# Re-slotting of the last adaLN weight tiles and re-timing of the second-group mLSTM scaling and norm work around the first expert gathers

A Trainium2 kernel in raw Bass, reviewed for correctness before it was run.

## The reference

~~~python
import math
import jax, jax.numpy as jnp
from jax import lax
import numpy as np
D_MODEL = 1024
BATCH = 1
SEQ = 256
DEPTH = 2
N_A_LAYERS = DEPTH // 2
N_B_LAYERS = DEPTH - N_A_LAYERS
EPS = 1e-6
N_ADA = 6
MLSTM_HEADS = 4
MLSTM_QK_DIM = D_MODEL // (2 * MLSTM_HEADS)
MLSTM_V_DIM = D_MODEL // MLSTM_HEADS
MLSTM_CHUNK = 64
GATE_SOFTCAP = 15.0
MLSTM_QK_W = MLSTM_HEADS * MLSTM_QK_DIM
MLSTM_V_W = MLSTM_HEADS * MLSTM_V_DIM
MLSTM_PROJ = 2 * MLSTM_QK_W + MLSTM_V_W + D_MODEL + 2 * MLSTM_HEADS
FOX_HEADS = 8
FOX_HEAD_DIM = D_MODEL // FOX_HEADS
Q_BLOCK = 128
PEER_HEADS = 8
PEER_KEYS = 128
PEER_EXPERTS = PEER_KEYS * PEER_KEYS
PEER_QUERY_DIM = 256
PEER_HALF = PEER_QUERY_DIM // 2
PEER_TOPK = 16
PEER_TOKEN_CHUNK = 128
kernel_name = "yoco_mlstm_fox_peer_adaln"
F32 = jnp.float32
def _ada_rmsnorm(x, gain, shift, scale):
    xf = x.astype(F32)
    xf = xf * lax.rsqrt(jnp.mean(xf * xf, axis=-1, keepdims=True) + EPS) * gain.astype(F32)
    return (xf * (1.0 + scale[:, None, :]) + shift[:, None, :]).astype(x.dtype)
def _head_rms(t, gain):
    tf = t.astype(F32)
    tf = tf * lax.rsqrt(jnp.mean(tf * tf, axis=-1, keepdims=True) + EPS) * gain.astype(F32)
    return tf.astype(t.dtype)
def _softcap(z):
    return GATE_SOFTCAP * jnp.tanh(z / GATE_SOFTCAP)
def _mlstm_chunk_step(carry, inp):
    C, n, m = carry
    q, k, v, ig, lf = inp
    L = q.shape[2]
    causal = jnp.tril(jnp.ones((L, L), dtype=bool))
    b = jnp.cumsum(lf, axis=-1)
    d_log = jnp.where(causal, b[..., :, None] - b[..., None, :] + ig[..., None, :], -jnp.inf)
    inter = b + m[..., None]
    m_t = jnp.maximum(inter, jnp.max(d_log, axis=-1))
    w = jnp.exp(d_log - m_t[..., None])
    a_inter = jnp.exp(inter - m_t)
    s = jnp.einsum('bhtd,bhsd->bhts', q, k) * w
    num = a_inter[..., None] * jnp.einsum('bhtd,bhde->bhte', q, C) + jnp.einsum('bhts,bhse->bhte', s, v)
    den = a_inter * jnp.einsum('bhtd,bhd->bht', q, n) + jnp.sum(s, axis=-1)
    h = num / jnp.maximum(jnp.abs(den), jnp.exp(-m_t))[..., None]
    b_last = b[..., -1]
    g = b_last[..., None] - b + ig
    m_new = jnp.maximum(b_last + m, jnp.max(g, axis=-1))
    w_s = jnp.exp(g - m_new[..., None])
    decay = jnp.exp(b_last + m - m_new)
    C_new = decay[..., None, None] * C + jnp.einsum('bhs,bhsd,bhse->bhde', w_s, k, v)
    n_new = decay[..., None] * n + jnp.einsum('bhs,bhsd->bhd', w_s, k)
    return (C_new, n_new, m_new), h
def _mlstm(xn, w_in, b_i, b_f, h_gain, w_out):
    B, S, _ = xn.shape
    H, DQK, DV, L = MLSTM_HEADS, MLSTM_QK_DIM, MLSTM_V_DIM, MLSTM_CHUNK
    NC = S // L
    p = xn @ w_in
    o1 = MLSTM_QK_W
    o2 = o1 + MLSTM_QK_W
    o3 = o2 + MLSTM_V_W
    o4 = o3 + D_MODEL
    o5 = o4 + H
    q = p[..., :o1].reshape(B, S, H, DQK).astype(F32) * (DQK ** -0.5)
    k = p[..., o1:o2].reshape(B, S, H, DQK).astype(F32)
    v = p[..., o2:o3].reshape(B, S, H, DV).astype(F32)
    o_gate = jax.nn.sigmoid(p[..., o3:o4])
    ig = _softcap(p[..., o4:o5].astype(F32) + b_i.astype(F32))
    lf = jax.nn.log_sigmoid(_softcap(p[..., o5:].astype(F32) + b_f.astype(F32)))
    def to_chunks(t):
        return t.reshape(B, NC, L, H, t.shape[-1]).transpose(1, 0, 3, 2, 4)
    def gate_chunks(t):
        return t.reshape(B, NC, L, H).transpose(1, 0, 3, 2)
    init = (jnp.zeros((B, H, DQK, DV), F32), jnp.zeros((B, H, DQK), F32), jnp.zeros((B, H), F32))
    _, h = lax.scan(_mlstm_chunk_step, init,
                    (to_chunks(q), to_chunks(k), to_chunks(v), gate_chunks(ig), gate_chunks(lf)))
    h = h.transpose(1, 0, 3, 2, 4).reshape(B, S, H, DV)
    h = _head_rms(h, h_gain.reshape(H, DV)).reshape(B, S, D_MODEL).astype(xn.dtype)
    return (o_gate * h) @ w_out
def _shared_kv(x, cs, ada_w, ada_b, norm_g, w_kv, b_f, k_gain):
    B, S, _ = x.shape
    mod = cs @ ada_w.astype(F32) + ada_b.astype(F32)
    sh, sc = jnp.split(mod, 2, axis=-1)
    xn = _ada_rmsnorm(x, norm_g, sh, sc)
    p = xn @ w_kv
    k = _head_rms(p[..., :D_MODEL].reshape(B, S, FOX_HEADS, FOX_HEAD_DIM), k_gain)
    v = p[..., D_MODEL:2 * D_MODEL].reshape(B, S, FOX_HEADS, FOX_HEAD_DIM)
    log_f = jax.nn.log_sigmoid(p[..., 2 * D_MODEL:].astype(F32) + b_f.astype(F32))
    f_cum = jnp.cumsum(log_f, axis=1).transpose(0, 2, 1)
    return k.transpose(0, 2, 1, 3), v.transpose(0, 2, 1, 3), f_cum
def _fox(xn, w_qo, q_gain, w_out, k, v, f_cum):
    B, S, _ = xn.shape
    p = xn @ w_qo
    q = _head_rms(p[..., :D_MODEL].reshape(B, S, FOX_HEADS, FOX_HEAD_DIM), q_gain).transpose(0, 2, 1, 3)
    o_gate = jax.nn.sigmoid(p[..., D_MODEL:])
    scale = FOX_HEAD_DIM ** -0.5
    outs = []
    for blk in range(S // Q_BLOCK):
        lo, hi = blk * Q_BLOCK, (blk + 1) * Q_BLOCK
        logits = jnp.einsum('bhqd,bhkd->bhqk', q[:, :, lo:hi], k[:, :, :hi]).astype(F32) * scale
        logits = logits + f_cum[:, :, lo:hi, None] - f_cum[:, :, None, :hi]
        mask = jnp.arange(hi)[None, :] <= jnp.arange(lo, hi)[:, None]
        probs = jax.nn.softmax(jnp.where(mask, logits, -jnp.inf), axis=-1)
        outs.append(jnp.einsum('bhqk,bhkd->bhqd', probs.astype(v.dtype), v[:, :, :hi]))
    att = jnp.concatenate(outs, axis=2).transpose(0, 2, 1, 3).reshape(B, S, D_MODEL)
    return (o_gate * att) @ w_out
def _peer(xn, wq, subkeys, u, v):
    B, S, D = xn.shape
    tokens = xn.reshape(B * S // PEER_TOKEN_CHUNK, PEER_TOKEN_CHUNK, D)
    K = PEER_TOPK
    def chunk(xc):
        T = xc.shape[0]
        q = (xc @ wq).reshape(T, PEER_HEADS, 2, PEER_HALF)
        s = jnp.einsum('thpd,pkd->thpk', q, subkeys).astype(F32)
        s_top, i_top = lax.top_k(s, K)
        cand_s = (s_top[:, :, 0, :, None] + s_top[:, :, 1, None, :]).reshape(T, PEER_HEADS, K * K)
        cand_i = (i_top[:, :, 0, :, None] * PEER_KEYS + i_top[:, :, 1, None, :]).reshape(T, PEER_HEADS, K * K)
        best_s, pos = lax.top_k(cand_s, K)
        idx = jnp.take_along_axis(cand_i, pos, axis=-1)
        gate = jax.nn.softmax(best_s, axis=-1)
        u_sel = jnp.take(u, idx, axis=0)
        act = jax.nn.gelu(jnp.einsum('thkd,td->thk', u_sel, xc).astype(F32), approximate=False)
        v_sel = jnp.take(v, idx, axis=0)
        return jnp.einsum('thk,thkd->td', (gate * act).astype(v.dtype), v_sel)
    return lax.map(chunk, tokens).reshape(B, S, D)
def setup_inputs(seed: int = 0) -> dict:
    key = jax.random.key(seed)
    ks = jax.random.split(key, 26)
    D = D_MODEL
    s = D ** -0.5
    def nrm(k, shape, scale):
        return jax.random.normal(k, shape, F32) * scale
    def gain(k, shape):
        return 1.0 + 0.02 * jax.random.normal(k, shape, F32)
    return {
        "x": nrm(ks[0], (BATCH, SEQ, D), 1.0),
        "c": nrm(ks[1], (BATCH, D), 1.0),
        "ada_w": nrm(ks[2], (DEPTH, D, N_ADA * D), s),
        "ada_b": nrm(ks[3], (DEPTH, N_ADA * D), 0.02),
        "mix_norm": gain(ks[4], (DEPTH, D)),
        "ffn_norm": gain(ks[5], (DEPTH, D)),
        "a_w_in": nrm(ks[6], (N_A_LAYERS, D, MLSTM_PROJ), s),
        "a_b_i": nrm(ks[7], (N_A_LAYERS, MLSTM_HEADS), 0.1),
        "a_b_f": 3.0 + 3.0 * jax.random.uniform(ks[8], (N_A_LAYERS, MLSTM_HEADS), F32),
        "a_h_norm": gain(ks[9], (N_A_LAYERS, D)),
        "a_w_out": nrm(ks[10], (N_A_LAYERS, D, D), s),
        "kv_ada_w": nrm(ks[11], (D, 2 * D), s),
        "kv_ada_b": nrm(ks[12], (2 * D,), 0.02),
        "kv_norm": gain(ks[13], (D,)),
        "kv_w": nrm(ks[14], (D, 2 * D + FOX_HEADS), s),
        "kv_b_f": 2.0 + 0.5 * jax.random.normal(ks[15], (FOX_HEADS,), F32),
        "kv_k_norm": gain(ks[16], (FOX_HEAD_DIM,)),
        "b_w_qo": nrm(ks[17], (N_B_LAYERS, D, 2 * D), s),
        "b_q_norm": gain(ks[18], (N_B_LAYERS, FOX_HEAD_DIM)),
        "b_w_out": nrm(ks[19], (N_B_LAYERS, D, D), s),
        "peer_wq": nrm(ks[20], (DEPTH, D, PEER_HEADS * PEER_QUERY_DIM), s),
        "peer_subkeys": nrm(ks[21], (DEPTH, 2, PEER_KEYS, PEER_HALF), PEER_HALF ** -0.5),
        "peer_u": nrm(ks[22], (DEPTH, PEER_EXPERTS, D), s),
        "peer_v": nrm(ks[23], (DEPTH, PEER_EXPERTS, D), PEER_HEADS ** -0.5),
    }
def reference(x, c, ada_w, ada_b, mix_norm, ffn_norm, a_w_in, a_b_i, a_b_f, a_h_norm, a_w_out,
              kv_ada_w, kv_ada_b, kv_norm, kv_w, kv_b_f, kv_k_norm, b_w_qo, b_q_norm, b_w_out,
              peer_wq, peer_subkeys, peer_u, peer_v):
    cs = jax.nn.silu(c.astype(F32))
    k_sh = v_sh = f_cum = None
    for l in range(DEPTH):
        mod = cs @ ada_w[l].astype(F32) + ada_b[l].astype(F32)
        sh1, sc1, g1, sh2, sc2, g2 = jnp.split(mod, N_ADA, axis=-1)
        xn = _ada_rmsnorm(x, mix_norm[l], sh1, sc1)
        if l < N_A_LAYERS:
            y = _mlstm(xn, a_w_in[l], a_b_i[l], a_b_f[l], a_h_norm[l], a_w_out[l])
        else:
            j = l - N_A_LAYERS
            y = _fox(xn, b_w_qo[j], b_q_norm[j], b_w_out[j], k_sh, v_sh, f_cum)
        x = x + (g1[:, None, :] * y.astype(F32)).astype(x.dtype)
        xn = _ada_rmsnorm(x, ffn_norm[l], sh2, sc2)
        y = _peer(xn, peer_wq[l], peer_subkeys[l], peer_u[l], peer_v[l])
        x = x + (g2[:, None, :] * y.astype(F32)).astype(x.dtype)
        if l == N_A_LAYERS - 1:
            k_sh, v_sh, f_cum = _shared_kv(x, cs, kv_ada_w, kv_ada_b, kv_norm, kv_w, kv_b_f, kv_k_norm)
    return x
_drawn_inputs = setup_inputs
def setup_inputs(seed=0):
    import zlib
    import numpy as np
    out = dict(_drawn_inputs(seed))
    spreads = {}
    factors = {'a_b_i': 8.0,
     'a_h_norm': 3.208,
     'kv_ada_b': 4.393,
     'kv_norm': 6.573,
     'kv_k_norm': 7.718,
     'b_q_norm': 8.0}
    for name, (base, spread) in spreads.items():
        noise = np.random.default_rng([zlib.crc32(name.encode()), seed]).standard_normal(out[name].shape)
        drawn = base * np.exp(spread * noise) if base else spread * noise
        out[name] = __import__('jax').numpy.asarray(drawn.astype(out[name].dtype))
    for name, factor in factors.items():
        out[name] = (out[name] * factor).astype(out[name].dtype)
    return out
~~~

## The kernel before

This version passed the check below.

Parts that the change does not touch are left out, as marked.

~~~python
from contextlib import ExitStack
import concourse.bass as bass
from concourse import mybir
F32 = mybir.dt.float32
F32R = mybir.dt.float32r
U32 = mybir.dt.uint32
ALU = mybir.AluOpType
ACT = mybir.ActivationFunctionType
AX = mybir.AxisListType
P = 128
D = 1024
DC = D // P
T = 256
G = T // P
EPS = 1e-6
NEG = -1e30
LOWEST = -3.0e38
N_ADA = 6
ML_H = 4
ML_DK = D // (2 * ML_H)
ML_DV = D // ML_H
CAP = 15.0
FX_H = 8
FX_D = D // FX_H
PR_H = 8
PR_KEYS = 128
PR_EXPERTS = PR_KEYS * PR_KEYS
PR_K = 16
PR_ROWS = 2 * PR_H
SEL = PR_H * PR_K
WCOLS = 512
MODS = 2 * N_ADA * DC + 2 * DC
def mod_col(layer, what):
    return (layer * N_ADA + what) * DC
SH1, SC1, G1, SH2, SC2, G2 = range(N_ADA)
KV_SH = 2 * N_ADA * DC
KV_SC = KV_SH + DC
MIX_NORM, FFN_NORM, KV_NORM, H_NORM, K_NORM, Q_NORM = 0, 2 * DC, 4 * DC, 5 * DC, 6 * DC, 6 * DC + 1
GAINS = 6 * DC + 2
# ... lines 40 to 45 left out
class Chip:
    def __init__(self, nc, ctx):
        self.nc = nc
        sb = lambda name, shape, dt=F32: ctx.enter_context(nc.sbuf_tensor(name, shape, dt))
# ... lines 50 to 57 left out
        self.pair = [ctx.enter_context(nc.psum_tensor(f"pair{k}", [P, 1024], F32)) for k in range(4)]
        self.bank = [self.pair[k // 2][:, (k % 2) * 512:(k % 2 + 1) * 512] for k in range(8)]
class Phase:
# ... lines 61 to 68 left out
    def sb(self, name, shape, dt=F32):
        return self.ctx.enter_context(self.nc.sbuf_tensor(f"{self.tag}_{name}", shape, dt))
    def sem(self, name):
        self.sems.append(self.nc.alloc_semaphore(f"{self.tag}_{name}"))
# ... lines 73 to 77 left out
VECTOR = "vector"
FEATURES = "features"
GROUP = "group"
# ... lines 81 to 131 left out
class AdaSum:
# ... lines 133 to 139 left out
    def load(self, eng, first, count):
        for n in range(first, first + count):
            m, k = divmod(n, DC)
            w, col, _ = self.mats[m]
            if self.before[n] is not None:
                eng.wait_ge(self.added, self.before[n] + 1)
            eng.dma_start(self.slots[self.slot_of[n]], w.rearrange("(p k) n -> p k n", k=DC)[:, k, col:col + D]
                          ).then_inc(self.loaded[self.slot_of[n]], 16)
    def add(self, eng, first, count):
        for n in range(first, first + count):
# ... lines 150 to 154 left out
            if k == 0 and m not in self.begun:
                eng.tensor_scalar(acc, src, factor, None, ALU.mult).then_inc(self.added, 1)
            else:
                eng.wait_ge(self.added, n)
                eng.scalar_tensor_tensor(out=acc, in0=src, scalar=factor, in1=acc, op0=ALU.mult, op1=ALU.add
                                         ).then_inc(self.added, 1)
class Behind:
    def __init__(self, pieces, shift):
        self.pieces, self.shift = pieces, shift
        self.at = next(pieces) + shift
    def upto(self, at):
        while self.at is not None and self.at <= at:
            tile = next(self.pieces, "end")
# ... lines 168 to 185 left out
def network(nc, chip, a, out):
    U_SLOTS = 8
    V_SLOTS = 10
    LAG, FIRST_LAG = 12, 17
    def lag(m):
        return (10 if m < G else max(LAG, FIRST_LAG - m // 2)) - max(0, m - (N - 48)) // 8
    BATCH = 4
    DIAGS = 16
    LAYERS = 2
    GROUPS = LAYERS * G
    N = GROUPS * SEL
    PAIRS = PR_H // 2
    PER = 2 * PR_K
    BLOCKS = GROUPS * PAIRS
    EDGES = list(range(0, PER, 2 * BATCH)) + list(range(PER, N + 1, BATCH))
    NEAR_AT = 48
    ACT_SHIFT, DVE_SHIFT, POOL_SHIFT = 8, 14, 14 + U_SLOTS
    EARLY = tuple(range(5, 44, 3))
    LATE = (N - 6, N - 4, N - 3)
    ON_DVE = EARLY + LATE
    EARLY_AT = {n: n + lag(n) + 1 for n in EARLY}
# ... lines 207 to 212 left out
    GATES = 2 * qk_cols + v_cols + D
    F_ROW = 32
    GATE_ROWS = F_ROW + ML_H
    with ExitStack() as ctx:
# ... lines 217 to 227 left out
        spare = ph.sb("spare", [P, 4 * T])
        x_tok = ph.sb("x_tok", [P, D])
        cols = ph.sb("cols", [P, 4 * N])
        row_ffn, row_mix = ph.sb("row_ffn", [P, D]), ph.sb("row_mix", [P, D])
# ... lines 232 to 234 left out
        weight_slots = [part.rearrange("p (c n) -> p c n", c=DC) for part in (
            u_all[:, 0:4 * D], v_all[:, 0:4 * D], v_all[:, 4 * D:8 * D], ph.sb("w0", [P, 4 * D])[:, :],
            ph.sb("w1", [P, 4 * D])[:, :])]
        o_cols = 2 * qk_cols + v_cols
# ... lines 239 to 247 left out
            blocks[f"wq{n}"] = (a["peer_wq"][0], n * WCOLS, GROUP, 4 - n % 2)
        for n in range(8):
            blocks[f"vec{n}"] = (a["ada_w"][1], G1 * D + n * WCOLS, VECTOR, 4 - n % 2)
        CHAIN = ("K0", "K1", "Q0", "Q1", "V0", "V1", "O0", "O1", "OUT0", "OUT1", "WQ0", "WQ1", "WQ2", "WQ3")
        source = [(wk, 0), (wk, 1), (wq, 0), (wq, 1), (wk, 2), (wk, 3), (wq, 2), (wq, 3), (a["b_w_out"][0], 0),
                  (a["b_w_out"][0], 1)] + [(a["peer_wq"][1], n) for n in range(4)]
        for g in range(G):
            for n, name in enumerate(CHAIN):
                blocks[f"{name}/{g}"] = (source[n][0], source[n][1] * WCOLS, GROUP, 4 - n % 2)
        FIRST = [(0, 0), (0, 1), (1, 0), (1, 1), (0, 2), (0, 3), (1, 2), (1, 3)]
        order = [("k", 0), ("k", 1), ("q", 0), ("q", 1), ("v0", 0), ("v0", 1), ("v1", 0), ("o0", 0), ("o1", 0),
                 ("out0", 0), ("out1", 0), ("wq0", 0), ("v1", 1), ("o1", 1), ("o0b", 1), ("wq1", 0), ("out0b", 1),
                 ("out1", 1)] + [(f"wq{j}", g) for g, j in FIRST[2:]]
        order += [(f"vec{n}", 0) for n in range(8)] + [(f"{name}/{g}", 0) for g in range(G) for name in CHAIN]
        pj = Project(ph, weight_slots, blocks, order)
        VECTORS = 8
        gate_in, gate_zero = ph.sem("gate_in"), ph.sem("gate_zero")
        so = [v_all[:, (8 + g) * D:(9 + g) * D] for g in range(G)]
        ada_slots = [src[:, n * D:(n + 1) * D] for src in (u_all, v_all) for n in range(8)] + so + [x_tok[:, :]]
        SO1_SLOT, TOK_SLOT = 17, 18
        ada_late = [(6, 7, 4, 5, SO1_SLOT, TOK_SLOT)[n % 6] for n in range(48, 72)]
        ada_late += [(6, 7, 4, 5, SO1_SLOT)[n % 5] for n in range(8)]
        TOK_FIRST, TOK_LAST = 48 + ada_late.index(TOK_SLOT), 71 - ada_late[23::-1].index(TOK_SLOT)
        ada = AdaSum(ph, chip, [(a["ada_w"][0], 0, sc0[:, 0:D]), (a["ada_w"][0], D, sc0[:, D:2 * D]),
                                (a["ada_w"][0], 2 * D, cols[:, 0:D]), (a["ada_w"][0], 3 * D, cols[:, D:2 * D]),
                                (a["ada_w"][0], 4 * D, sc0[:, 0:D]), (a["ada_w"][0], 5 * D, sc0[:, D:2 * D]),
                                (a["ada_w"][1], D, row_ffn[:, :]), (a["ada_w"][1], 0, B[:, :]),
                                (a["kv_ada_w"], 0, flat[:, 0:D]), (a["kv_ada_w"], D, flat[:, D:2 * D])],
                     ada_slots, [n if n < 16 else (4, 5, 6, 7, 16, 17)[(n - 16) % 6] for n in range(48)] + ada_late, {2: gate_in})
        ADA = 80
        mq = flat[:, 0:D].rearrange("p (h t) -> p h t", h=ML_H)
        mk = flat[:, D:2 * D].rearrange("p (h t) -> p h t", h=ML_H)
        mv = v[:, :, :].rearrange("p g (h d) -> p g h d", h=ML_H)
        pw = [spare[:, 0:512], diags[:, 0:512], diags[:, 512:1024]]
        ti, tf, soft, Bs = (E[0:ML_H, n * T:(n + 1) * T] for n in range(4))
        ai, M, em = (F[0:ML_H, n * T:(n + 1) * T] for n in range(3))
        sk = x_tok[:, 0:512].rearrange("p (r d) -> p r d", r=2 * LAYERS)
        vecb, vecg = x_tok[0:MODS, 512:512 + P], x_tok[0:GAINS, 640:640 + P]
        xT = work[:, 2 * D:4 * D].rearrange("p (g c t) -> p g c t", g=G, c=DC)
        dot, act, w = (cols[:, n * N:(n + 1) * N] for n in range(3))
# ... lines 288 to 366 left out
        NORM = {(0, 0, 1): 0, (0, 1, 1): 1, (0, 0, 2): 2, (0, 1, 2): 3,
                (1, 0, 1): 4, (1, 0, 2): 5, (1, 1, 1): 6, (1, 1, 2): 7}
        RANK = {(0, g, j): r for r, (g, j) in enumerate(FIRST)}
        RANK.update({(1, g, j): 8 + 4 * g + j for g in range(G) for j in range(4)})
        QUERY_AT = {2: 6, 3: 9, 4: 12, 5: 16, 6: 21, 7: 26}
        ROW_AT, VEC_AT, VEC_EVERY = 46, 52, 8
        VEC_END = VEC_AT + VEC_EVERY * (VECTORS - 1) + 3
        def slower(tiles):
            return tiles * 7 // 5
        START = [SEL * (g + 1) for g in range(G)]
        BATCHES = [2, 4]
        WIDTH = [P, 2 * P]
        before = [0, BATCHES[0]]
        END = [39, 46]
        WQ_EVERY = 5
        AUX = bank[7]
# ... lines 383 to 392 left out
        def _(eng):
# ... lines 394 to 403 left out
            eng.dma_start(cols[0:1, 0:D], a["ada_b"][0:1, G1 * D:(G1 + 1) * D]).then_inc(gate_in, 16)
            eng.wait_ge(ada.added, 10)
            pj.load(eng, "k")
            eng.wait_ge(ada.added, 12)
            pj.load(eng, "q")
            eng.wait_ge(ada.added, 16)
            for name in ("v0", "v1", "o0", "o1", "out0", "out1", "wq0"):
                pj.load(eng, name)
            eng.dma_start(wf[:, :, :], wk.rearrange("(c p) n -> p c n", p=P)[:, :, 2 * D:2 * D + FX_H]
                          ).then_inc(f_in, 16)
            eng.wait_ge(ada.added, 62)
            for name in ["o0b", "wq1", "out0b"] + wide:
                pj.load(eng, name)
# ... lines 417 to 427 left out
        def _(eng):
# ... lines 429 to 444 left out
                              pattern=[[-1, P]], channel_multiplier=1).then_inc(const_done, 1)
            def norm_root(i):
                eng.wait_ge(mean_done, i + 1)
                rsqrt(eng, chip, ss[:, i:i + 1], [P, 1]).then_inc(root_done, 1)
            def mlstm_root(g):
                eng.wait_ge(hmean, g + 1)
                rsqrt(eng, chip, rr[:, g, :], [P, ML_H]).then_inc(hroot, 1)
            eng.wait_ge(const_done, 1)
            norm_root(0)
            norm_root(1)
            ada.load(eng, 16, TOK_FIRST - 16)
            eng.wait_ge(sk_ps, 1)
            ada.load(eng, TOK_FIRST, 55 - TOK_FIRST)
            mlstm_root(0)
            ada.load(eng, 55, 11)
            norm_root(2)
            ada.load(eng, 66, 14)
            def roots():
                yield 2 - POOL_SHIFT
                mlstm_root(1)
                yield 22 - POOL_SHIFT
                norm_root(3)
                for g in range(G):
                    s = START[g]
                    yield s + slower(4)
                    norm_root(NORM[1, g, 1])
                    yield s + slower(14)
                    eng.wait_ge(hmean_done, 2 * g + 1)
                    rsqrt(eng, chip, hss[:, :], [P, FX_H]).then_inc(hroot_done, 1)
                    yield s + slower(18)
                    eng.wait_ge(hmean_done, 2 * g + 2)
                    rsqrt(eng, chip, hss[:, :], [P, FX_H]).then_inc(hroot_done, 1)
                    yield s + slower(END[g]) + slower(9)
                    norm_root(NORM[1, g, 2])
            def gather(rows, n, slot, landed):
                i, k = divmod(n, PER)
                eng.indirect_dma_start(slot, None, rows,
                                       bass.IndirectOffsetOnAxis(ap=idx[:, i, k:k + 1], axis=0)).then_inc(landed, 16)
            behind = Behind(roots(), POOL_SHIFT)
            eng.wait_ge(pj.done, pj.through("o1", 1))
            m = 0
            for n in range(N + LAG):
                if n < N:
                    if n == 0:
                        eng.wait_ge(idx_first, 1)
                    elif n == PR_K or n % PER == 0:
                        eng.wait_ge(idx_done, n // PER + 1)
                    if n >= U_SLOTS:
                        eng.wait_ge(dot_done, n - U_SLOTS + 1)
                    if n == 4:
                        eng.wait_ge(ada.added, ADA)
                    behind.upto(n)
                    gather(u_rows, n, ub[n % U_SLOTS], u_in[n % U_SLOTS])
                while m < N and m + lag(m) <= n:
                    if m == 0:
                        eng.wait_ge(y_ready, G)
                    if m == G:
                        eng.wait_ge(pj.done, pj.through("out1", 1))
                    if m - V_SLOTS in EARLY:
                        eng.wait_ge(early_added, EARLY.index(m - V_SLOTS) + 1)
                    elif m >= V_SLOTS:
                        eng.wait_ge(summed, on_pe(m - V_SLOTS + 1))
                    gather(v_rows, m, vb[m % V_SLOTS], v_in[m % V_SLOTS])
                    m += 1
        @block.tensor
        def _(eng):
            def turn(dst, src):
                for c in range(DC):
                    mm = eng.transpose(dst[:, c * P:(c + 1) * P], src[:, c * P:(c + 1) * P], chip.ident[:, :])
                return mm
            def column_sums(src, first, count, to):
                for j in range(count):
                    mm = eng.matmul(to[:, j:j + 1], src[:, (first + j) * P:(first + j + 1) * P], chip.ones[:, 0:1],
                                    start=True, stop=True)
                mm.then_inc(ada_ps, 1)
            eng.wait_ge(ident_done, 1)
            eng.wait_ge(const_done, 2)
            eng.wait_ge(rows_in, 16 * 8)
            eng.transpose(AUX[:, 128:128 + MODS], vecb, chip.ident[0:MODS, 0:MODS])
            eng.transpose(AUX[:, 256:256 + GAINS], vecg, chip.ident[0:GAINS, 0:GAINS]).then_inc(vec_turned, 1)
            eng.wait_ge(sk_in, 16)
            for n in range(2 * LAYERS):
                mm = eng.transpose(bank[6][:, n * P:(n + 1) * P], sk[:, n, :], chip.ident[:, :])
            mm.then_inc(sk_ps, 1)
            for g in range(G):
                eng.wait_ge(xs_done, g + 1)
                turn(pair[g], (A, B)[g]).then_inc(x_turned, 1)
            eng.wait_ge(ada.added, DC)
            eng.wait_ge(vec_read, 2)
            column_sums(sc0, 0, DC, AUX[:, 0:DC])
            eng.wait_ge(ada.added, 2 * DC)
            column_sums(sc0, DC, DC, AUX[:, DC:2 * DC])
            eng.wait_ge(xT_done, G)
            eng.wait_ge(wg_in, 32)
# ... lines 539 to 569 left out
            def sums(g, dst):
# ... lines 571 to 576 left out
                if g == 1:
                    eng.wait_ge(mod_ready, 2)
                    eng.wait_ge(ada.added, 8 * DC)
                    column_sums(B, 0, DC, AUX[:, 4 * DC:5 * DC])
                for h in range(ML_H):
# ... lines 582 to 592 left out
            pj.whole(eng, "o1", 0, bank[6], C)
            eng.wait_ge(ada.added, 4 * DC)
            for half in range(2):
                mm = eng.matmul(pair[1][:, half * 512:(half + 1) * 512], chip.ones[:, :], cols[:, half * 512:(half + 1) * 512],
# ... lines 597 to 607 left out
            column_sums(cols, DC, DC, AUX[:, 2 * DC:3 * DC])
            eng.wait_ge(ada.added, 5 * DC)
            column_sums(sc0, 0, DC, AUX[:, 3 * DC:4 * DC])
            eng.wait_ge(sd_done, 3)
            pj.part(eng, "v1", 1, bank[0], Dw, 0)
            eng.wait_ge(xs_done, 3)
            turn(pair[2], A).then_inc(x_turned, 1)
            def query(r, name, src, half):
                if r >= 2 and half == 0:
                    eng.wait_ge(q_copied, r - 1)
# ... lines 618 to 665 left out
            eng.wait_ge(sc_done, 2)
            eng.wait_ge(ada.added, 6 * DC)
            column_sums(sc0, DC, DC, bank[5][:, 0:DC])
            def first_queries():
# ... lines 670 to 694 left out
            def vectors():
# ... lines 696 to 698 left out
                yield ROW_AT + 2
                eng.wait_ge(ada.added, ADA)
                column_sums(row_ffn, 0, DC, bank[6][:, 4 * VECTORS:4 * VECTORS + DC])
                yield ROW_AT + 3
# ... lines 703 to 887 left out
        def _(eng):
# ... lines 889 to 898 left out
            for dst, src, at, n in vectors_in:
                eng.dma_start(dst[at:at + n, :], src).then_inc(rows_in, 16)
            eng.dma_start(sk, a["peer_subkeys"].rearrange("l h k d -> k (l h) d")).then_inc(sk_in, 16)
            eng.wait_ge(c_in, 16)
# ... lines 903 to 906 left out
            def scale(i, g):
                eng.wait_ge(root_done, i + 1)
                eng.activation((A, B)[g if i < 4 else 0], x[:, g, :], ACT.Copy, scale=ss[:, i:i + 1]).then_inc(xs_done, 1)
            def evacuate(dst, src, coef, shift, first, count):
                for c in range(first, first + count):
                    done = eng.activation(dst[:, c * P:(c + 1) * P], src[:, c * P:(c + 1) * P], ACT.Identity,
# ... lines 913 to 929 left out
            eng.wait_ge(x_turned, 2)
            evacuate(Dw, pair[1], coef_mix[0], mod_col(0, SH1), 0, DC).then_inc(xT_done, 1)
            eng.wait_ge(bias_ready, 2)
            eng.wait_ge(gates_ps, 1)
# ... lines 934 to 942 left out
            for name, dst, banks in (("k", mk, bank[4:6]), ("q", mq, bank[0:2])):
                for n in range(2):
                    eng.wait_ge(pj.done, pj.through(name, n))
                    eng.activation(dst[:, 2 * n:2 * n + 2, :], banks[n][:, :].rearrange("p (h t) -> p h t", h=2), ACT.Copy
                                   ).then_inc(ml_evac, 1)
            def take_values(name, g, at, src):
                eng.wait_ge(pj.done, pj.through(name, g))
                eng.activation(v[:, g, at:at + WCOLS], src[:, :], ACT.Copy).then_inc(ml_evac, 1)
            take_values("v0", 0, 0, bank[2])
            take_values("v0", 1, 0, bank[3])
# ... lines 953 to 959 left out
            eng.wait_ge(pj.done, pj.through("o0", 0))
            eng.wait_ge(ada.added, 6 * DC)
            eng.activation(so[0][:, 0:WCOLS], bank[1][:, :], ACT.Sigmoid).then_inc(so_done0, 1)
            def head_squares(g, src):
                eng.wait_ge(num_ps, g + 1)
                for h in range(ML_H):
                    done = eng.activation((E, A)[g][:, h * ML_DV:(h + 1) * ML_DV], src[:, h * ML_DV:(h + 1) * ML_DV],
                                          ACT.Square, accum_out=ssq[:, g, h:h + 1])
                done.then_inc(num_sq, 1)
            head_squares(0, pair[2])
            eng.wait_ge(pj.done, pj.through("o1", 0))
            eng.activation(so[0][:, WCOLS:2 * WCOLS], bank[6][:, :], ACT.Sigmoid).then_inc(so_done0, 1)
            eng.wait_ge(row_ps, 1)
            eng.activation(row_mix[:, :], pair[1][:, :], ACT.Copy).then_inc(row_copied, 1)
            def take_y(g, src, dst):
                eng.wait_ge(ml_turned, g + 1)
                for c in range(DC):
# ... lines 977 to 994 left out
            eng.wait_ge(mod_ready, 2)
            evacuate(C, pair[2], coef_ffn[0], mod_col(0, SH2), DC // 2, DC // 2).then_inc(xn_done, 1)
            def copy_query(r, name, g):
                eng.wait_ge(pj.done, pj.through(name, g))
# ... lines 999 to 1012 left out
            def copy_tokens(layer, g):
                eng.wait_ge(tok_turned, layer * (G + 1) + g + 1)
                if layer:
                    eng.wait_ge(dot_done, SEL * (g + 1) + NEAR_AT)
                    eng.wait_ge(tok_near, g + 2)
                else:
                    eng.wait_ge(ada.added, TOK_LAST + 1)
                eng.activation(x_tok[:, :], pair[2][:, :], ACT.Copy).then_inc(copied, 1)
            def copy_half(half, copied):
                eng.wait_ge(tok_turned, 2 + half)
                eng.wait_ge(dot_done, NEAR_AT)
                eng.wait_ge(tok_near, 1)
                eng.activation(x_tok[:, half * 512:(half + 1) * 512], AUX[:, :], ACT.Copy).then_inc(copied, 1)
            copy_query(0, "wq0", 0)
            copy_turned(0)
            copy_scores(0, sc[0], 0)
            take_values("v1", 1, WCOLS, bank[0])
            copy_tokens(0, 0)
            eng.wait_ge(pj.done, pj.through("o1", 1))
            eng.wait_ge(ada.added, ADA)
            eng.activation(so[1][:, WCOLS:2 * WCOLS], bank[2][:, :], ACT.Sigmoid).then_inc(so_done0, 1)
            head_squares(1, pair[0])
            eng.wait_ge(pj.done, pj.through("o0b", 1))
            eng.activation(so[1][:, 0:WCOLS], bank[3][:, :], ACT.Sigmoid).then_inc(so_done0, 1)
            exponent(0)
            take_y(1, pair[0], F)
            copy_query(1, "wq1", 0)
            copy_turned(1)
            copy_scores(1, sc[0], 1)
            activate(0)
            def near_tokens(q):
                eng.wait_ge(copied, q + 1)
                eng.activation(acc[(q + 1) % 2][:, :], x_tok[:, :], ACT.Copy).then_inc(tok_near, 1)
            def first_queries():
                yield 7 - ACT_SHIFT
                eng.wait_ge(x_mix, 2)
                square(3, 1)
                scale(3, 1)
                yield 9 - ACT_SHIFT
                eng.wait_ge(x_turned, 4)
                evacuate(F, pair[1], coef_ffn[0], mod_col(0, SH2), DC // 2, DC // 2).then_inc(xn_done, 1)
                yield QUERY_AT[2] + 1
                eng.wait_ge(xn_done, 4)
                near_tokens(0)
                for r in range(2, 8):
                    g, j = FIRST[r]
                    yield QUERY_AT[r] + 2
                    copy_query(r, f"wq{j}", g)
                    yield QUERY_AT[r] + 4
                    copy_turned(r)
                    yield QUERY_AT[r] + 6
                    copy_scores(r, sc[g], j)
                yield QUERY_AT[7] + 10
                copy_half(0, half_copied)
                yield QUERY_AT[7] + 13
                copy_half(1, copied)
            def vectors():
                yield ROW_AT + 6
                eng.wait_ge(ada_ps, 9)
                rows.act(eng, 0, row_ffn, pair[2])
                for u in range(VECTORS):
# ... lines 1074 to 1081 left out
            def chain(g):
# ... lines 1083 to 1093 left out
                for half in (1, 0):
                    if half == 0:
                        eng.wait_ge(xkv_done, 2 * g + 1)
                    evacuate(C, pair[2], coef_mix[1], mod_col(1, SH1), half * DC // 2, DC // 2).then_inc(xq_done, 1)
                yield s + slower(9)
                eng.wait_ge(f_ps, g + 1)
# ... lines 1100 to 1168 left out
                eng.wait_ge(x_turned, second + 1)
                evacuate(C, pair[2], coef_ffn[1], mod_col(1, SH2), DC // 2, DC // 2).then_inc(xn_done, 1)
                yield e + slower(14)
                copy_tokens(1, g)
# ... lines 1173 to 1212 left out
        def _(eng):
# ... lines 1214 to 1285 left out
            def route_first():
                eng.wait_ge(sc_done, 1)
                wide = [P, PR_K, PR_K]
                for h in range(2):
# ... lines 1290 to 1312 left out
                                                    chip.iota[:, 0:PR_K].unsqueeze(1).to_broadcast(wide), ALU.is_equal))
                             for half in range(2)]
                    masked = []
                    for half in range(2):
                        eng.wait_ge(dve_step, equal[half])
                        masked.append(step(eng.tensor_tensor(eq[:, half, h, :, :], eq[:, half, h, :, :],
                                                             topf[:, 2 * h + half, :].unsqueeze(1).to_broadcast(wide),
                                                             ALU.mult)))
                    cut = slice(h * PR_K, (h + 1) * PR_K)
                    for half in range(2):
                        eng.wait_ge(dve_step, masked[half])
                        step(eng.tensor_reduce(key[:, half, cut], eq[:, half, h, :, :], AX.X, ALU.add))
                    eng.wait_ge(dve_step, n_step.n)
                    eng.wait_ge(dve_step, step(eng.scalar_tensor_tensor(
                        out=key[:, 0, cut], in0=key[:, 0, cut], scalar=float(PR_KEYS), in1=key[:, 1, cut],
                        op0=ALU.mult, op1=ALU.add)))
                    eng.tensor_scalar(idx[:, 0, cut], key[:, 0, cut], 0.0, None, ALU.add
                                      ).then_inc((idx_first, idx_done)[h], 1)
                    if h == 0:
                        eng.wait_ge(ada_ps, 5)
                        eng.wait_ge(num_sq, 2)
                        add_mod(mod_col(1, SH1), AUX[:, 4 * DC:5 * DC], DC)
                        mlstm_scale(1)
            def normalise(i):
                eng.wait_ge(exp_done, i + 1)
                eng.wait_ge(dve_step, step(eng.tensor_reduce(gsum[:, :], gate[:, i, :, :], AX.X, ALU.add)))
                eng.wait_ge(dve_step, step(eng.reciprocal(gsum[:, :], gsum[:, :])))
                eng.wait_ge(dve_step, step(eng.tensor_tensor(
                    gate[:, i, :, :], gate[:, i, :, :], gsum[:, :].unsqueeze(2).to_broadcast([P, 2, PR_K]), ALU.mult)))
            def weigh(b):
                first, end = EDGES[b], EDGES[b + 1]
                cols = slice(first, end)
                i, k = divmod(first, PER)
                eng.wait_ge(gelu_done, b + 1)
                eng.tensor_tensor(w[:, cols], act[:, cols],
                                  gate[:, i, :, :].rearrange("p h k -> p (h k)")[:, k:k + end - first], ALU.mult
                                  ).then_inc(w_done, 1)
            READY = {8: START[0] + slower(END[0]) + slower(20), 12: START[1] + slower(END[1]) + slower(20)}
            READY.update({i: QUERY_AT[RANK[0, i // PAIRS, i % PAIRS]] + 10 for i in range(2, 2 * PAIRS)})
            def routes():
                yield 9 - DVE_SHIFT
                for n, _ in enumerate(route(1)):
                    if n % 2:
# ... lines 1356 to 1360 left out
            def mean(i):
                eng.wait_ge(ss_done, i + 1)
                eng.tensor_scalar(ss[:, i:i + 1], ss[:, i:i + 1], 1.0 / D, EPS, ALU.mult, ALU.add).then_inc(mean_done, 1)
            def evacuate(dst, src, coef, shift, first, count):
                for c in range(first, first + count):
                    done = eng.tensor_scalar(dst[:, c * P:(c + 1) * P], src[:, c * P:(c + 1) * P], coef[:, c:c + 1],
                                             chip.mod[:, shift + c:shift + c + 1], ALU.mult, ALU.add)
                return done
            def coefficients(dst, scale, gain):
                return eng.scalar_tensor_tensor(out=dst[:, :], in0=chip.mod[:, scale:scale + DC], scalar=1.0,
                                                in1=chip.gains[:, gain:gain + DC], op0=ALU.add, op1=ALU.mult)
            def add_mod(at, src, count):
                return step(eng.tensor_tensor(chip.mod[:, at:at + count], chip.mod[:, at:at + count], src, ALU.add))
            def add_mix(g, y):
                tmp = (A, B)[g]
                eng.wait_ge(dve_step, step(eng.tensor_tensor(tmp, y[:, :], row_mix[:, :], ALU.mult)))
                eng.tensor_tensor(x[:, g, :], x[:, g, :], tmp, ALU.add).then_inc(x_mix, 1)
            def add_ffn(q):
# ... lines 1379 to 1389 left out
                eng.tensor_tensor(x[:, g, :], x[:, g, :], A, ALU.add).then_inc(x_ffn, 1)
            def mlstm_scale(g):
                eng.wait_ge(num_sq, g + 1)
                d, e, r = den[:, g, :], ecol[:, g, :], rr[:, g, :]
                eng.wait_ge(dve_step, step(eng.tensor_copy(r, AUX[:, 112 + g * ML_H:112 + (g + 1) * ML_H])))
                eng.wait_ge(dve_step, step(eng.scalar_tensor_tensor(out=d, in0=r, scalar=-1.0, in1=r, op0=ALU.mult,
                                                                    op1=ALU.max)))
# ... lines 1397 to 1400 left out
                eng.tensor_scalar(r, r, 1.0 / ML_DV, EPS, ALU.mult, ALU.add).then_inc(hmean, 1)
            def mlstm_y(g, src):
                dst = (A, B)[g]
                eng.wait_ge(hroot, g + 1)
# ... lines 1405 to 1418 left out
            eng.wait_ge(vec_turned, 1)
            eng.tensor_copy(chip.mod[:, :], AUX[:, 128:128 + MODS]).then_inc(vec_read, 1)
            eng.tensor_copy(chip.gains[:, :], AUX[:, 256:256 + GAINS]).then_inc(vec_read, 1)
            ada.add(eng, 10, 6)
            eng.wait_ge(bias_in, 32)
            eng.tensor_scalar(bi[:, :], bi[:, :], 1.0 / CAP, None, ALU.mult).then_inc(bias_ready, 1)
            eng.tensor_scalar(bfg[:, :], bfg[:, :], 1.0 / CAP, None, ALU.mult).then_inc(bias_ready, 1)
            eng.wait_ge(vec_read, 2)
            eng.wait_ge(ada_ps, 2)
            eng.wait_ge(dve_step, add_mod(mod_col(0, SH1), AUX[:, 0:2 * DC], 2 * DC))
            coefficients(coef_mix[0], mod_col(0, SC1), MIX_NORM).then_inc(mod_ready, 1)
            eng.wait_ge(mod_ready, 1)
            eng.wait_ge(x_turned, 1)
            evacuate(C, pair[0], coef_mix[0], mod_col(0, SH1), 0, DC).then_inc(xT_done, 1)
            ada.add(eng, 16, 6)
            eng.wait_ge(logf_done, 1)
# ... lines 1435 to 1442 left out
            eng.wait_ge(cols_ps, 1)
            eng.tensor_copy(acol[:, :, :], AUX[:, 96:96 + G * ML_H]).then_inc(cols_done, 1)
            eng.tensor_copy(ecol[:, :, :], AUX[:, 96 + G * ML_H:96 + 2 * G * ML_H]).then_inc(cols_done, 1)
            ada.add(eng, 40, 4)
            def masked(n, dst, row_bank):
# ... lines 1448 to 1459 left out
            ada.add(eng, 44, 5)
            mlstm_scale(0)
            ada.add(eng, 49, 4)
            mlstm_y(0, pair[2])
            ada.add(eng, 53, 1)
            eng.wait_ge(pw_done, 2)
            masked(2, pw[2], bank[0])
            weighed(1, 2, bank[1])
            weighed(2, 3, bank[6])
            ada.add(eng, 54, 6)
            eng.wait_ge(pj.done, pj.through("out1", 0))
            eng.wait_ge(row_copied, 1)
            add_mix(0, pair[1])
            ada.add(eng, 60, 1)
            mean(2)
            eng.wait_ge(ada_ps, 4)
            eng.wait_ge(dve_step, add_mod(mod_col(0, SH2), AUX[:, 2 * DC:4 * DC], 2 * DC))
            coefficients(coef_ffn[0], mod_col(0, SC2), FFN_NORM).then_inc(mod_ready, 1)
            ada.add(eng, 61, 3)
            eng.wait_ge(mod_ready, 2)
            eng.wait_ge(x_turned, 3)
            evacuate(C, pair[2], coef_ffn[0], mod_col(0, SH2), 0, DC // 2).then_inc(xn_done, 1)
            ada.add(eng, 64, 16)
            route_first()
            mlstm_y(1, pair[0])
            def vectors():
                yield 12 - DVE_SHIFT
                eng.wait_ge(pj.done, pj.through("out1", 1))
                add_mix(1, pair[1])
                yield 13 - DVE_SHIFT
                mean(3)
                yield 16 - DVE_SHIFT
                eng.wait_ge(x_turned, 4)
                evacuate(F, pair[1], coef_ffn[0], mod_col(0, SH2), 0, DC // 2).then_inc(xn_done, 1)
                yield 17 - DVE_SHIFT
                eng.wait_ge(ada_ps, 6)
                at = mod_col(0, G2)
                eng.tensor_tensor(chip.mod[:, at:at + DC], chip.mod[:, at:at + DC], bank[5][:, 0:DC], ALU.add
                                  ).then_inc(mod_ready, 1)
                yield ROW_AT - 4
                eng.wait_ge(x_turned, 4)
                rows.dve(eng, mod_col(0, G2))
                yield VEC_END + 1
                eng.wait_ge(vec_ps, VECTORS)
                add_mod(mod_col(1, G1), bank[6][:, 0:4 * DC], 4 * DC)
                add_mod(mod_col(1, SC1), bank[6][:, 4 * DC:5 * DC], DC)
                eng.wait_ge(dve_step, add_mod(KV_SH, bank[6][:, 5 * DC:7 * DC], 2 * DC))
                for coef, at, gain in ((coef_mix[1], mod_col(1, SC1), MIX_NORM + DC), (coef_kv, KV_SC, KV_NORM), (coef_ffn[1], mod_col(1, SC2), FFN_NORM + DC)):
                    last = step(coefficients(coef, at, gain))
                eng.wait_ge(dve_step, last)
                eng.wait_ge(rows.spread, 1)
                rows.dve(eng, mod_col(1, G1))
            def chain(g):
                s, e = START[g], START[g] + slower(END[g])
# ... lines 1514 to 1541 left out
                def head_mean(i, squares):
# ... lines 1543 to 1547 left out
                    eng.tensor_scalar(hss[:, :], hss[:, :], 1.0 / FX_D, EPS, ALU.mult, ALU.add
                                      ).then_inc(hmean_done, 1)
                def head_scale(i, src):
                    eng.wait_ge(hroot_done, i + 1)
                    if i % 2:
# ... lines 1553 to 1623 left out
                eng.wait_ge(x_turned, second + 1)
                evacuate(C, pair[2], coef_ffn[1], mod_col(1, SH2), 0, DC // 2).then_inc(xn_done, 1)
                if g == 1:
                    yield e + slower(12) + 5 * WQ_EVERY
# ... lines 1628 to 1634 left out
            def add_early(m):
# ... lines 1636 to 1641 left out
                else:
                    eng.wait_ge(early_added, i)
                    added = eng.scalar_tensor_tensor(out=B, in0=tile, scalar=factor, in1=B, op0=ALU.mult, op1=ALU.add)
                added.then_inc(early_added, 1)
            ahead = Behind(routes(), DVE_SHIFT)
            behind = Behind(everything(), DVE_SHIFT)
# ... lines 1648 to 1694 left out
_INS = ["x", "c", "ada_w", "ada_b", "mix_norm", "ffn_norm", "a_w_in", "a_b_i", "a_b_f", "a_h_norm", "a_w_out",
        "kv_ada_w", "kv_ada_b", "kv_norm", "kv_w", "kv_b_f", "kv_k_norm", "b_w_qo", "b_q_norm", "b_w_out",
        "peer_wq", "peer_subkeys", "peer_u", "peer_v"]
def kernel(**inputs):
# ... lines 1699 to 1703 left out
    for name in _INS:
# ... lines 1705 to 1708 left out
        args[name] = nc.dram_tensor(f"in_{name}", v.shape, mybir.dt.from_np(v.dtype), kind="ExternalInput").ap()
    out = nc.dram_tensor("out_x", (T, D), F32, kind="ExternalOutput").ap()
# ... lines 1711 to 1714 left out
~~~

## The change

The change shortens the path from the end of the adaLN sums to the first PEER gathers. The last eight adaLN tiles get two further landing buffers, `so[0]` and `A`, so fewer loads wait for an earlier add. The Vector engine now routes the first head pair after ten of the last sixteen adds, then scales mLSTM group 1, and only then adds the final six tiles. Scalar waits only for the tiles that use `so[1]` and `x_tok`, and the roots, mix and norm steps move by a tile or two to match.

~~~diff
--- before.py
+++ after.py
@@ -262,12 +262,12 @@
         pj = Project(ph, weight_slots, blocks, order)
         VECTORS = 8
         gate_in, gate_zero = ph.sem("gate_in"), ph.sem("gate_zero")
         so = [v_all[:, (8 + g) * D:(9 + g) * D] for g in range(G)]
-        ada_slots = [src[:, n * D:(n + 1) * D] for src in (u_all, v_all) for n in range(8)] + so + [x_tok[:, :]]
-        SO1_SLOT, TOK_SLOT = 17, 18
+        ada_slots = [src[:, n * D:(n + 1) * D] for src in (u_all, v_all) for n in range(8)] + so + [x_tok[:, :], A]
+        SO0_SLOT, SO1_SLOT, TOK_SLOT, A_SLOT = 16, 17, 18, 19
         ada_late = [(6, 7, 4, 5, SO1_SLOT, TOK_SLOT)[n % 6] for n in range(48, 72)]
-        ada_late += [(6, 7, 4, 5, SO1_SLOT)[n % 5] for n in range(8)]
+        ada_late += [6, 7, 4, 5, SO0_SLOT, A_SLOT, 6, 7]
         TOK_FIRST, TOK_LAST = 48 + ada_late.index(TOK_SLOT), 71 - ada_late[23::-1].index(TOK_SLOT)
         ada = AdaSum(ph, chip, [(a["ada_w"][0], 0, sc0[:, 0:D]), (a["ada_w"][0], D, sc0[:, D:2 * D]),
                                 (a["ada_w"][0], 2 * D, cols[:, 0:D]), (a["ada_w"][0], 3 * D, cols[:, D:2 * D]),
                                 (a["ada_w"][0], 4 * D, sc0[:, 0:D]), (a["ada_w"][0], 5 * D, sc0[:, D:2 * D]),
@@ -459,11 +459,11 @@
             ada.load(eng, 55, 11)
             norm_root(2)
             ada.load(eng, 66, 14)
             def roots():
-                yield 2 - POOL_SHIFT
+                yield 4 - POOL_SHIFT
                 mlstm_root(1)
-                yield 22 - POOL_SHIFT
+                yield 21 - POOL_SHIFT
                 norm_root(3)
                 for g in range(G):
                     s = START[g]
                     yield s + slower(4)
@@ -490,11 +490,11 @@
                     elif n == PR_K or n % PER == 0:
                         eng.wait_ge(idx_done, n // PER + 1)
                     if n >= U_SLOTS:
                         eng.wait_ge(dot_done, n - U_SLOTS + 1)
+                    behind.upto(n)
                     if n == 4:
                         eng.wait_ge(ada.added, ADA)
-                    behind.upto(n)
                     gather(u_rows, n, ub[n % U_SLOTS], u_in[n % U_SLOTS])
                 while m < N and m + lag(m) <= n:
                     if m == 0:
                         eng.wait_ge(y_ready, G)
@@ -1028,9 +1028,9 @@
             copy_scores(0, sc[0], 0)
             take_values("v1", 1, WCOLS, bank[0])
             copy_tokens(0, 0)
             eng.wait_ge(pj.done, pj.through("o1", 1))
-            eng.wait_ge(ada.added, ADA)
+            eng.wait_ge(ada.added, 72)
             eng.activation(so[1][:, WCOLS:2 * WCOLS], bank[2][:, :], ACT.Sigmoid).then_inc(so_done0, 1)
             head_squares(1, pair[0])
             eng.wait_ge(pj.done, pj.through("o0b", 1))
             eng.activation(so[1][:, 0:WCOLS], bank[3][:, :], ACT.Sigmoid).then_inc(so_done0, 1)
@@ -1047,9 +1047,8 @@
                 yield 7 - ACT_SHIFT
                 eng.wait_ge(x_mix, 2)
                 square(3, 1)
                 scale(3, 1)
-                yield 9 - ACT_SHIFT
                 eng.wait_ge(x_turned, 4)
                 evacuate(F, pair[1], coef_ffn[0], mod_col(0, SH2), DC // 2, DC // 2).then_inc(xn_done, 1)
                 yield QUERY_AT[2] + 1
                 eng.wait_ge(xn_done, 4)
@@ -1327,13 +1326,8 @@
                         out=key[:, 0, cut], in0=key[:, 0, cut], scalar=float(PR_KEYS), in1=key[:, 1, cut],
                         op0=ALU.mult, op1=ALU.add)))
                     eng.tensor_scalar(idx[:, 0, cut], key[:, 0, cut], 0.0, None, ALU.add
                                       ).then_inc((idx_first, idx_done)[h], 1)
-                    if h == 0:
-                        eng.wait_ge(ada_ps, 5)
-                        eng.wait_ge(num_sq, 2)
-                        add_mod(mod_col(1, SH1), AUX[:, 4 * DC:5 * DC], DC)
-                        mlstm_scale(1)
             def normalise(i):
                 eng.wait_ge(exp_done, i + 1)
                 eng.wait_ge(dve_step, step(eng.tensor_reduce(gsum[:, :], gate[:, i, :, :], AX.X, ALU.add)))
                 eng.wait_ge(dve_step, step(eng.reciprocal(gsum[:, :], gsum[:, :])))
@@ -1478,16 +1472,21 @@
             ada.add(eng, 61, 3)
             eng.wait_ge(mod_ready, 2)
             eng.wait_ge(x_turned, 3)
             evacuate(C, pair[2], coef_ffn[0], mod_col(0, SH2), 0, DC // 2).then_inc(xn_done, 1)
-            ada.add(eng, 64, 16)
+            ada.add(eng, 64, 10)
             route_first()
+            eng.wait_ge(ada_ps, 5)
+            eng.wait_ge(num_sq, 2)
+            add_mod(mod_col(1, SH1), AUX[:, 4 * DC:5 * DC], DC)
+            mlstm_scale(1)
+            ada.add(eng, 74, 6)
             mlstm_y(1, pair[0])
             def vectors():
-                yield 12 - DVE_SHIFT
+                yield 13 - DVE_SHIFT
                 eng.wait_ge(pj.done, pj.through("out1", 1))
                 add_mix(1, pair[1])
-                yield 13 - DVE_SHIFT
+                yield 14 - DVE_SHIFT
                 mean(3)
                 yield 16 - DVE_SHIFT
                 eng.wait_ge(x_turned, 4)
                 evacuate(F, pair[1], coef_ffn[0], mod_col(0, SH2), 0, DC // 2).then_inc(xn_done, 1)
~~~

## The check

The check is the build for the chip, then a run in the instruction-level simulator with its race detector on. The run must end, and the outputs must be finite and agree with the reference within bounds. The ways it can end:

A. it passes
B. a data race: two accesses to the same memory (SBUF, PSUM or DRAM) that nothing orders, a PSUM bank conflict among them
C. a semaphore race: a wait that different increments can meet, or an increment or clear that is not ordered with a wait and can change what the wait sees
D. deadlock or hang: instructions wait on each other for ever, whether the build finds the cycle, the simulator stops, or the run times out
E. NaN or inf turns up in an output or on the way
F. wrong values: finite, but they differ from the reference by more than the check allows
G. a read of memory that was never written or still holds another tile's data, or an access out of bounds
H. the build refuses the kernel: no space, an operand or instruction that the hardware rules do not allow, or a check of the builder such as low-precision accumulation
I. the chip stops the program with an error

## The review, before the run

**Slot schedule.** Tiles 48..71 cycle over slots 6, 7, 4, 5, 17, 18. Tiles 72..79 now use 6, 7, 4, 5, 16, 19, 6, 7. `load` waits only for the add of the previous tile in the same slot:
- 72 needs `added` 67, 73 needs 68, 74 needs 69 and 75 needs 70.
- 76 (slot 16, previous tile 44) needs only 45.
- 77 (slot 19) is the first tile in its slot, so `before` should be None and it has no wait.
- 78 needs 73 and 79 needs 74.

Pool issues these in order, so loads 76 and 77 can go out once `added` reaches 70.

**`so[0]`, slot 16.** Its reader should be `mlstm_y(0, pair[2])` on Vector, which precedes `ada.add(eng, 53, 1)`. `added` at 70 therefore covers that read and the Sigmoid writes before it. The later V gather into that memory follows Pool's `wait_ge(ada.added, ADA)` at n == 4. Safe.

**`so[1]` and `x_tok`.** The last tiles there are 70 and 71, so Scalar's relaxed `wait_ge(ada.added, 72)` covers both. Safe for those buffers.

**`A`, slot 19.** The last earlier users are `scale(2, 0)`, which writes it, and `turn(pair[2], A)`, which reads it. Vector waits `x_turned` 3 before `ada.add(eng, 64, 10)`, so `added` at 70 closes both.

One more user remains. `head_squares(1, pair[0])` writes its Square results to `(E, A)[g]`, which is `A` for g = 1. Four heads of 256 columns fill all 1024 columns.

- Scalar reaches it after `pj.done` for o1/1, `added` >= 72 and `num_ps` >= 2.
- Pool issues the DMA of tile 77 into the same columns after `added` >= 70. It waits neither for `num_sq` nor for anything else Scalar signals.
- Scalar does not wait for tile 77 to land or be added. For the add, that would need `added` >= 78.

Neither order is enforced. Vector waits `num_sq` 2 before `ada.add(eng, 74, 6)`, and its add of 77 presumably waits for the load. That orders each write before the read, but not the two writes against each other.

As the Trainium skill's "DMA: Bandwidth & Descriptors" page states, a DMA's landing is known only from its completion semaphore. Pool having issued the load proves nothing to Scalar. If the squares land last, tile 77 of the KV scale matrix is replaced by squares, and the values are wrong as well.

The old code had no such overlap, because `A` was not a landing slot. The old `wait_ge(ada.added, ADA)` on Scalar would have covered it. It cannot simply return, because the last six adds now follow `num_sq` 2. This place deserves the least trust.

**Deadlock.**
- Vector's first ten adds raise `added` to 74, which satisfies Scalar's 72 and the load of 79.
- `head_squares(1)` then gives `num_sq` 2, `mlstm_scale(1)` gives `hmean` 2, and adds 74..79 need nothing further from Pool.
- Pool runs `behind.upto(n)` before the ADA wait at n == 4, so `mlstm_root(1)` is issued and `mlstm_y(1)` gets `hroot` 2.
- Pool at n = 21 needs 14 dots, and Vector reaches `mean(3)` around tile 14. No cycle is visible.
- Dropping Scalar's `yield 9 - ACT_SHIFT` makes it wait for `x_turned` 4 directly after `scale(3, 1)`. PE's turn needs that scale and no later Scalar work that is visible.

**Other memory.** `B` as the destination of `mlstm_y(1)` follows `ada_ps` 5, so its column sums are finished. Mat 9 accumulates in `flat[:, D:2 * D]` in the same tile order as before. The reads of `AUX` move after routing, and PE's later writes there are only partly visible, so some risk stays.

**Numerics and build.** Summation order is unchanged, `A` is a [128, 1024] F32 landing area like the others, and no new operand form appears.

Chances: A 6%, B 83%, C 1%, D 4%, E 1%, F 4%, G 0.5%, H 0.3%, I 0.2%.

Forecast: B.

## The result

The version failed with a data race.

~~~text
RaceCondition: Single-core race (core 0)
WRITE(net_work) without proper synchronization with prior op WRITE(net_work) that updates net_ada_loaded19 to 16, but this WRITE only waited on net_ada_loaded19 >= 0. The prior op is SDMA packets on SWDGE queue 0 (qPoolDynamic) engines 0,1,2,3,4,5,6,7,8,9,10,11,12,13,14,15 (#77 on engine 0).
Prior Instruction I-331 :  PL DMACopy out=[dt.float32@net_work_set:[[6144, 128], [1, 1024]]] in=[dt.float32@in_kv_ada_w_set+11264:[[16384, 128], [1, 1024]]] queue=qPoolDynamic mode=Copy oob_is_err=True cce_op=AluOpType.bypass single_packet=False ant_dge_precooked=False  update:S[net_ada_loaded19]+=16
Current Instruction I-7945 : ACT Activation wait:S[net_num_ps]>=2 out=[dt.float32@net_work_set:[[6144, 128], [1, 256]], dt.float32@net_ssq_ml_set+4:[[8, 128], [1, 1]]] in=[dt.float32@pair0_set:[[1024, 128], [1, 256]], 0, 1, 0] func=ActivationFunctionType.Square 
~~~

## The repair

A later version passed the same check. Against the failing version:

~~~diff
--- before.py
+++ after.py
@@ -257,22 +257,22 @@
         FIRST = [(0, 0), (0, 1), (1, 0), (1, 1), (0, 2), (0, 3), (1, 2), (1, 3)]
         order = [("k", 0), ("k", 1), ("q", 0), ("q", 1), ("v0", 0), ("v0", 1), ("v1", 0), ("o0", 0), ("o1", 0),
                  ("out0", 0), ("out1", 0), ("wq0", 0), ("v1", 1), ("o1", 1), ("o0b", 1), ("wq1", 0), ("out0b", 1),
                  ("out1", 1)] + [(f"wq{j}", g) for g, j in FIRST[2:]]
         order += [(f"vec{n}", 0) for n in range(8)] + [(f"{name}/{g}", 0) for g in range(G) for name in CHAIN]
         pj = Project(ph, weight_slots, blocks, order)
         VECTORS = 8
         gate_in, gate_zero = ph.sem("gate_in"), ph.sem("gate_zero")
         so = [v_all[:, (8 + g) * D:(9 + g) * D] for g in range(G)]
-        ada_slots = [src[:, n * D:(n + 1) * D] for src in (u_all, v_all) for n in range(8)] + so + [x_tok[:, :], A]
-        SO0_SLOT, SO1_SLOT, TOK_SLOT, A_SLOT = 16, 17, 18, 19
+        ada_slots = [src[:, n * D:(n + 1) * D] for src in (u_all, v_all) for n in range(8)] + so + [x_tok[:, :]]
+        SO0_SLOT, SO1_SLOT, TOK_SLOT = 16, 17, 18
         ada_late = [(6, 7, 4, 5, SO1_SLOT, TOK_SLOT)[n % 6] for n in range(48, 72)]
-        ada_late += [6, 7, 4, 5, SO0_SLOT, A_SLOT, 6, 7]
+        ada_late += [6, 7, 4, 5, SO0_SLOT, 6, 7, 4]
         TOK_FIRST, TOK_LAST = 48 + ada_late.index(TOK_SLOT), 71 - ada_late[23::-1].index(TOK_SLOT)
         ada = AdaSum(ph, chip, [(a["ada_w"][0], 0, sc0[:, 0:D]), (a["ada_w"][0], D, sc0[:, D:2 * D]),
                                 (a["ada_w"][0], 2 * D, cols[:, 0:D]), (a["ada_w"][0], 3 * D, cols[:, D:2 * D]),
                                 (a["ada_w"][0], 4 * D, sc0[:, 0:D]), (a["ada_w"][0], 5 * D, sc0[:, D:2 * D]),
                                 (a["ada_w"][1], D, row_ffn[:, :]), (a["ada_w"][1], 0, B[:, :]),
                                 (a["kv_ada_w"], 0, flat[:, 0:D]), (a["kv_ada_w"], D, flat[:, D:2 * D])],
                      ada_slots, [n if n < 16 else (4, 5, 6, 7, 16, 17)[(n - 16) % 6] for n in range(48)] + ada_late, {2: gate_in})
         ADA = 80
         mq = flat[:, 0:D].rearrange("p (h t) -> p h t", h=ML_H)
@@ -1467,25 +1467,25 @@
             ada.add(eng, 60, 1)
             mean(2)
             eng.wait_ge(ada_ps, 4)
             eng.wait_ge(dve_step, add_mod(mod_col(0, SH2), AUX[:, 2 * DC:4 * DC], 2 * DC))
             coefficients(coef_ffn[0], mod_col(0, SC2), FFN_NORM).then_inc(mod_ready, 1)
             ada.add(eng, 61, 3)
             eng.wait_ge(mod_ready, 2)
             eng.wait_ge(x_turned, 3)
             evacuate(C, pair[2], coef_ffn[0], mod_col(0, SH2), 0, DC // 2).then_inc(xn_done, 1)
-            ada.add(eng, 64, 10)
+            ada.add(eng, 64, 11)
             route_first()
             eng.wait_ge(ada_ps, 5)
             eng.wait_ge(num_sq, 2)
             add_mod(mod_col(1, SH1), AUX[:, 4 * DC:5 * DC], DC)
             mlstm_scale(1)
-            ada.add(eng, 74, 6)
+            ada.add(eng, 75, 5)
             mlstm_y(1, pair[0])
             def vectors():
                 yield 13 - DVE_SHIFT
                 eng.wait_ge(pj.done, pj.through("out1", 1))
                 add_mix(1, pair[1])
                 yield 14 - DVE_SHIFT
                 mean(3)
                 yield 16 - DVE_SHIFT
                 eng.wait_ge(x_turned, 4)
~~~

## Which parts matter

Each of these was run through the same check:

- only the part of the repair at lines 266 to 269 (from `ada_slots = [src[:, n * D:(n + 1) * D] for src in (u_all, v_all) for n`) of the failing version: passed the check
- only the part of the repair at lines 1476 to 1476 (from `ada.add(eng, 64, 10)`) of the failing version: failed with a data race, as before
- only the part of the repair at lines 1482 to 1482 (from `ada.add(eng, 74, 6)`) of the failing version: failed with a data race, as before

## Why

**The fault.** The change made `A` a landing buffer for adaLN tiles: `so + [x_tok[:, :], A]`, with `A_SLOT` = 19. `A` was already the scratch output of the group 1 squares. `head_squares(1, pair[0])` writes its elementwise result to `(E, A)[g]`, and g = 1 selects `A`.

**Which tile.** `ada_late` starts at tile 48 and its first 24 entries end at tile 71. The new tail `[6, 7, 4, 5, SO0_SLOT, A_SLOT, 6, 7]` therefore puts tile 77 in slot 19.

The message confirms this. Its source is `in_kv_ada_w_set+11264` with a partition step of 16384 = 8 × 2048. The offset 11264 is 5 × 2048 + 1024, which is k = 5 and column D of matrix 9, so n = 9 × 8 + 5 = 77.

The current instruction writes 256 columns at the same start in `net_work`, and puts its accumulator at `net_ssq_ml_set+4`. With `ML_H` = 4 that is g = 1, h = 0, the first Square of `head_squares(1, pair[0])`.

**Why nothing orders the two writes.**
- Tile 77 is the only tile in slot 19, so its load has no earlier add to wait for. Pool issues it in order behind tile 75, whose slot-5 wait is `added` >= 70.
- Scalar reaches the squares after `eng.wait_ge(ada.added, 72)`, the sigmoid, and `eng.wait_ge(num_ps, g + 1)`. None of these shows that tile 77 has landed, or that it has been held back.
- Nothing shown that Pool waits for before it issues load 77 follows `num_sq` 2.

The tool says the same: the write "only waited on net_ada_loaded19 >= 0", while the DMA raises that semaphore to 16.

**What either order does.** Vector adds tile 77 in `ada.add(eng, 74, 6)`, after `eng.wait_ge(num_sq, 2)`, so that add always follows the squares. If the squares land first, the tile overwrites scratch. The visible use of the squares is their sum in `ssq`, so nothing visible is lost. If the tile lands first, the squares replace it, and the second half of the `kv_ada_w` sum takes squares in place of weights for k = 5.

The old `eng.wait_ge(ada.added, ADA)` on Scalar cannot simply be put back. Vector's adds 74 to 79 come after its wait for `num_sq` 2, and Scalar would give that only after waiting for those same adds.

**The repair.** The slot lines, lines 266 to 269, remove `A` from `ada_slots` and make the tail `[6, 7, 4, 5, SO0_SLOT, 6, 7, 4]`. Tiles 77, 78 and 79 now follow tiles 72, 73 and 74 in slots 6, 7 and 4, and their loads wait for `added` 73, 74 and 75. The DMA no longer touches `A`. This part alone passed, and it takes away one of the two racing writers, so it is a cure and not a silencing of the check.

The two other lines, `ada.add(eng, 64, 11)` and `ada.add(eng, 75, 5)`, have nothing to do with the race. Each alone failed as before. Neither makes sense alone: by reading, the first would add tile 74 twice and the second never, so those runs show only that the race was still there. Together they add tile 74 before `route_first()`, so load 79, which needs `added` 75, can go out before the routing. That is timing.

Since the slot lines alone pass, the change's other edits are not at fault in this check. These include the relaxed wait for 72, the use of `so[0]`, the moved `behind.upto(n)` and the changed yields.

**Not settled.** The failing run stopped at the race, so no wrong output was seen.

## On a chip

The fault would do harm on a chip whenever the squares land after tile 77: the add would then take squares for weights, the values would be wrong, and no error would be raised by anything shown. This rests on the code and on the Trainium skill's "Trainium Architecture — The Big Picture" page, which calls unsynchronised concurrent access to the same memory a real hazard. How often the harmful order would occur is not shown.

## The review in hindsight

The review named the fault, the two instructions and the letter. The deciding step was "One more user remains.": after closing `scale(2, 0)` and `turn(pair[2], A)`, it went on through the users of `A` and found `(E, A)[g]` with g = 1.

It then asked for an order in both directions. Pool issues tile 77 after `added` 70 and waits for nothing that Scalar signals after these squares, while of the adds Scalar waits only for 72. It also separated the order of each write before the add, which `num_sq` and the load semaphore give, from the order between the two writes, which nothing gives. The message reports exactly that second gap.

It saw that the old ADA wait could not come back, because the last six adds now follow `num_sq` 2. The repair accordingly changes the slot and leaves Scalar's wait for 72 as it was.

The points it closed as safe (`so[0]`, `so[1]`, `x_tok`, no deadlock) agree with the run of the slot lines alone, which keeps those edits and passes.

## What to carry to other kernels

When a change turns an existing scratch region into a DMA landing slot, list every reader and writer of that region, including an activation whose elementwise output is thrown away and only its accumulator kept. A slot's first load has no earlier occupant to wait for, so a ring's own waits do not protect it against users outside the ring that the adds counted by those waits are not ordered after. Two writers that are each ordered before a common reader are not thereby ordered against each other. When a wait is relaxed from a final count to a smaller one, check again which buffers the final count used to cover.
